# A change to a kernel

A Trainium2 kernel in raw Bass. Each change is traced through the code before it is run; then its result is given, and at the end why.

## The inputs

From the reference program:

~~~python
D_MODEL = 1024
BATCH = 1
SEQ = 512
DEPTH = 1
DEC_BATCH = 8
DEC_SEQ = 1
PAST_LEN = 4096
PAGE_SIZE = 128
W_CONF = D_MODEL // 2
CONF_K = 31
POOL_WINDOWS = (2, 4, 8, 16)
N_POOL_GROUPS = 4
W_POOL = D_MODEL // 2
POOL_GW = W_POOL // N_POOL_GROUPS
POOL_OUT_GW = D_MODEL // N_POOL_GROUPS
POOL_BUF = 15
W_SC = D_MODEL // 2
SC_K = 3
N_BRANCH = 3
SPLIT_SIZES = (W_CONF, W_CONF, W_POOL, W_SC, W_SC, W_SC, D_MODEL, D_MODEL, D_MODEL)
D_IN = 2 * W_CONF + W_POOL + 3 * W_SC + N_BRANCH * D_MODEL
N_GROUPS = 4
EXP_PER_GROUP = 4
N_EXPERTS = N_GROUPS * EXP_PER_GROUP
TOP_K_INNER = 2
D_FF_EXPERT = D_MODEL // 2
EPS = 1e-6
kernel_name = "hybrid_conv_pool_shortconv_hmoe_step"
~~~

The reference program's inputs, by name, type and shape:

~~~text
x_prompt: float32 [1, 512, 1024]
x_sample: float32 [8, 1, 1024]
state_conf: float32 [1, 8, 30, 512]
state_pool: float32 [1, 8, 15, 512]
state_sconv: float32 [1, 8, 2, 512]
c_prompt: float32 [1, 1024]
c_sample: float32 [8, 1024]
w_ada: float32 [1, 1024, 6144]
b_ada: float32 [1, 6144]
norm1_g: float32 [1, 1024]
norm2_g: float32 [1, 1024]
final_g: float32 [1024]
w_in: float32 [1, 1024, 6144]
conf_dw: float32 [1, 31, 512]
conf_dw_b: float32 [1, 512]
conf_ln_g: float32 [1, 512]
conf_ln_b: float32 [1, 512]
conf_pw: float32 [1, 512, 1024]
pool_w: float32 [1, 4, 128, 256]
pool_scale: float32 [1, 1024]
sc_dw: float32 [1, 3, 512]
sc_out: float32 [1, 512, 1024]
w_o: float32 [1, 1024, 1024]
router_g: float32 [1, 1024, 4]
router_g_b: float32 [1, 4]
router_e: float32 [1, 1024, 16]
router_e_b: float32 [1, 16]
exp_w1: float32 [1, 16, 1024, 512]
exp_w3: float32 [1, 16, 1024, 512]
exp_w2: float32 [1, 16, 512, 1024]
~~~

## The kernel

This version passes the check below. Parts that the changes do not touch are left out, as marked.

~~~python
from contextlib import ExitStack
import numpy as np
import concourse.bass as bass
from concourse import mybir
ALU = mybir.AluOpType
ACT = mybir.ActivationFunctionType
AX = mybir.AxisListType
F32 = mybir.dt.float32
F32R = mybir.dt.float32r
BF16 = mybir.dt.bfloat16
I32 = mybir.dt.int32
P = 128
D = 1024
KD = D // P
NP = 512
ND = 8
NT = NP + ND
# ... lines 18 to 20 left out
KW = W // P
# ... lines 22 to 39 left out
G_NAT = 2
G_HEAD = 4
G_GAP = 2
ITEMS = [("a", g) for g in range(G_NAT, G_HEAD)] + [("z", 0), ("z", 1)]
# ... lines 44 to 46 left out
A_AT = {g: ITEMS.index(("a", g)) for g in range(G_NAT, G_ADA - G_GAP)}
Z_AT = [ITEMS.index(("z", g)) for g in range(G_IN)]
N_HEAD = 4 * (G_HEAD - G_NAT)
# ... lines 50 to 63 left out
R_BIAS = 41
N_PARAM = 45
def trunk_step(nc, x_prompt, x_sample, state_conf, state_pool, state_sconv, c_prompt, c_sample, w_ada,
# ... lines 67 to 73 left out
    with ctx:
        def sb(name, shape, dt=F32):
            return ctx.enter_context(nc.sbuf_tensor(name, shape, dt))
        def sem(name):
            return ctx.enter_context(nc.semaphore(name))
        raw = sb("raw", [P, RAW, QUARTER])
        w_hi = sb("w_hi", [P, SPLIT, QUARTER], F32R)
        w_lo = sb("w_lo", [P, SPLIT, QUARTER], F32R)
        hT_hi = sb("hT_hi", [P, KD, NT], F32R)
        hT_lo = sb("hT_lo", [P, KD, NT], F32R)
        region_a = sb("region_a", [P, 3 * KD * NT])
        region_b = sb("region_b", [P, 13500])
        pT = sb("pT", [P, KW, N_PARAM])
        confT = sb("confT", [P, KW, ND, CK - 1])
        poolT = sb("poolT", [P, KW, ND, PB])
        sconvT = sb("sconvT", [P, KW, ND, SK - 1])
        cT = sb("cT", [P, KD, C_LO + 16], F32R)
        fold = sb("fold", [C_LO + 16, ND + 1])
        scaleT = sb("scaleT", [P, KD, ND + 1])
        shiftT = sb("shiftT", [P, KD, ND + 1])
        ident = sb("ident", [P, P])
        ones_w = sb("ones_w", [P, P])
        before = sb("before", [P, P], BF16)
        ones16 = sb("ones16", [P, P], BF16)
        sums = sb("sums", [P, 4, 2 * NTILE])
        wrouter = sb("wrouter", [P, KD, NR])
# ... lines 100 to 107 stand in the diff
        slot_i = sb("slot_i", [P, 2, NTILE], I32)
        table = sb("table", [P, 3], I32)
        kept_mark = sb("kept_mark", [1, TURN], I32)
        tile_expert = sb("tile_expert", [P, MAX_TILES], I32)
        fresh_flags = sb("fresh_flags", [P, 2, MAX_TILES], I32)
        slot_idx = sb("slot_idx", [P, 1], I32)
        slot_tokens = sb("slot_tokens", [P, LISTED], I32)
        slot_no = sb("slot_no", [P, P], I32)
        tok_parts = sb("tok_parts", [P, NTILE, 2], BF16)
        ps = ctx.enter_context(nc.psum_tensor("ps", [P, 8, 512], F32))
        def carve(region, at, *dims):
            n = int(np.prod(dims))
            v = region[:, at:at + n]
            if len(dims) == 2:
                return v.rearrange("p (a b) -> p a b", b=dims[1])
            if len(dims) == 3:
                return v.rearrange("p (a b c) -> p a b c", b=dims[1], c=dims[2])
            return v
        def slot(ring, s, k):
            return ring[:, s, :].rearrange("p (k n) -> p k n", k=k)
        def raw_place(n, turn=None):
            if n < N_APART:
                count, step = 1, TURN // RAW
                place, ready = nat_place[n], apart_ready[n]
            elif n < N_EXP:
                m = n - N_APART
                count, step = m // RAW + 1, TURN // RAW
                place = raw[:, m % RAW, :]
                ready = raw_ready[m % RAW]
            else:
                c, base = n - N_EXP, N_EXP - N_APART
                if c % TURN < RAW:
                    s = (base + c % TURN) % RAW
                    place, ready = raw[:, s, :], raw_ready[s]
                    count = (base - s + RAW - 1) // RAW + c // TURN + 1
                else:
                    place, ready = more_raw[c % TURN - RAW], more_ready[c % TURN - RAW]
                    count = c // TURN + 1
                step = 1
            return place, ready, 16 * count if turn is None else turn * (16 * step) + 16 * count
        def split_slot(n):
            return (n - (n > N_MIX)) % SPLIT
        def splits(n):
            return n + 1 - (n > N_MIX)
        x_in = carve(region_a, 0, NTILE, D)
        conf_raw = carve(region_a, 5120, 2, W)
        pool_raw = carve(region_a, 6144, W)
# ... lines 155 to 160 stand in the diff
        gates = carve(region_a, 0, 3 * KD, NT)
        x1 = carve(region_a, 0, NTILE, D)
        bvec = carve(region_a, 5120, 5, D)
        G2, FG, G1, SH2, SC2 = range(5)
        sc2_dec = carve(region_a, 10240, D)
        n2b = carve(region_a, 11264, D)
        more_raw = [region_a[:, at:at + QUARTER] for at in range(7168, 12288, QUARTER)]
        mod = region_b[0:C_LO + 16, 0:2 * D]
        xnT = carve(region_b, 4280, KD, NP)
        nat_place = [region_b[:, at:at + QUARTER] for at in (2048, 3072, 8376, 9400, 10424, 11448, 12472)]
        nat_place.append(region_a[:, 9728:9728 + QUARTER])
        UA, UB, UC = CK - 1 + NT, PB + NT, SK - 1 + NT
        ua = carve(region_b, 0, KW, UA)
        va = carve(region_b, 2200, KW, NT)
        ub = carve(region_b, 4280, KW, UB)
        pooled = carve(region_b, 6420, KW, NT)
        uc = carve(region_b, 8500, KW, UC)
        sbr = carve(region_b, 10588, KW, NT)
        squares = carve(region_b, 0, KW, NT)
        rstdT = carve(region_b, 4280, NT)
        tail = carve(region_b, 8500, 3, W)[0:40]
        h2 = [carve(region_b, at, D) for at in (0, 1024, 6144)]
        h2T = carve(region_b, 2048, KD, P)
        t_row = carve(region_b, 3072, D)
        sq_row = carve(region_b, 4096, D)
        xg = carve(region_b, 5120, D)
# ... lines 187 to 216 left out
        nat_ready = [sem(f"nat_ready{h}") for h in range(4 * G_NAT)]
# ... lines 218 to 252 left out
        modT_done = sem("modT_done")
# ... lines 254 to 258 left out
        xT_done = sem("xT_done")
        xT_out = sem("xT_out")
# ... lines 261 to 331 left out
        dve_step = sem("dve_step")
# ... lines 333 to 376 left out
        row_loads = [
            (params[R_TAPS:R_TAPS + CK, :], conf_dw[0]),
            (params[R_STAPS:R_STAPS + SK, :], sc_dw[0]),
            (params[R_CB:R_CB + 1, :], conf_dw_b),
            (params[R_LG:R_LG + 1, :], conf_ln_g),
            (params[R_LB:R_LB + 1, :], conf_ln_b),
            (params[R_N1:R_N1 + 2, :], norm1_g.rearrange("a (h c) -> (a h) c", h=2)),
            (params[R_PS:R_PS + 2, :], pool_scale.rearrange("a (h c) -> (a h) c", h=2)),
            (params[R_BIAS:R_BIAS + 4, :], b_ada[0, 0:2 * D].rearrange("(h c) -> h c", h=4)),
        ]
        state_loads = [
            (sconv_raw[0:16, :], state_sconv[0].rearrange("s r c -> (s r) c")),
            (conf_raw[0:120, 0, :], state_conf[0, 0:4].rearrange("s r c -> (s r) c")),
            (conf_raw[0:120, 1, :], state_conf[0, 4:8].rearrange("s r c -> (s r) c")),
            (pool_raw[0:120, :], state_pool[0].rearrange("s r c -> (s r) c")),
        ]
        block = ctx.enter_context(nc.Block())
        @block.sync
        def _(sp):
            ada_v = w_ada[0].rearrange("(k p) n -> p k n", p=P)
            in_v = w_in[0].rearrange("(k p) n -> p k n", p=P)
            wo_v = w_o[0].rearrange("(k p) n -> p k n", p=P)
            sp.dma_start(c_raw[0:ND, :], c_sample).then_inc(ld_c, 16)
            sp.dma_start(c_raw[ND:ND + 1, :], c_prompt).then_inc(ld_c, 16)
            def load(n, k, src):
                place, ready, _ = raw_place(n)
                sp.dma_start(place.rearrange("p (k n) -> p k n", k=k), src).then_inc(ready, 16)
            def quarter(n):
                kind, g = ITEMS[n // 4]
                k = 2 * (n % 4)
                load(n, 2, (ada_v if kind == "a" else in_v)[:, k:k + 2, g * COLS:(g + 1) * COLS])
# ... lines 408 to 419 stand in the diff
                    for dst, src in state_loads:
                        sp.dma_start(dst, src).then_inc(ld_states, 16)
                elif n == N_HEAD + RAW:
                    sp.wait_ge(ssq_ready, NTILE)
                    sp.wait_ge(turned, 2)
                    sp.wait_ge(nat_used, 4 * G_NAT)
                    sp.dma_start(mod_rest, b_ada[0, 2 * D:5 * D].partition_broadcast(ND + 1)).then_inc(ld_mod, 16)
                if n < N_APART:
                    sp.wait_ge(nat_used, n + 1)
                elif n >= RAW + N_APART:
                    sp.wait_ge(hi_done, n - RAW + 1)
                    sp.wait_ge(lo_done, n - RAW + 1)
                quarter(n)
                if n == 4 * A_AT[G_ADA - G_GAP - 1] + 4 + RAW:
                    sp.wait_ge(mod_ready, G_ADA - G_GAP - G_NAT)
                    sp.dma_start(mod_dram, mod_rest).then_inc(mod_stored, 16)
            def free(n):
                if n - RAW == N_MIX:
                    sp.wait_ge(mix_done, 11)
                else:
                    sp.wait_ge(hi_done, splits(n - RAW))
                    sp.wait_ge(lo_done, splits(n - RAW))
            free(N_MIX)
            load(N_MIX, 4, pool_w[0].rearrange("g p n -> p g n"))
            for b, w in enumerate((sc_out, conf_pw)):
# ... lines 445 to 523 left out
        def _(pe):
# ... lines 525 to 527 left out
                return pe.matmul(out, pairs[1], moving[0], start=False, stop=stop)
            def split_weights(n, k):
                return slot(w_hi, split_slot(n), k), slot(w_lo, split_slot(n), k)
            for m in range(4):
                pe.sem_inc(set_free[m], 1)
            pe.sem_inc(y_out_done, 1)
            pe.sem_inc(y_stored, 1)
            pe.wait_ge(const_ready, 2)
            pe.wait_ge(silu_c_ready, 1)
            for k in range(KD):
                t = pe.transpose(ps[:, 0, 9 * k:9 * k + 9], c_raw[0:ND + 1, k * P:(k + 1) * P], ident[0:ND + 1, 0:ND + 1])
            t.then_inc(turned, 1)
            def ada_quarter(n, bank):
                q = n % 4
                pe.wait_ge(lo_done, n + 1)
                hi, lo = split_weights(n, 2)
                for k in range(2):
                    kk = 2 * q + k
                    pe.matmul(ps[0:C_LO + 16, bank, :], cT[:, kk, :], hi[:, k, :], start=(kk == 0), stop=False)
                    m = pe.matmul(ps[0:C_LO + 16, bank, :], cT[:, kk, :], lo[:, k, :], start=False, stop=(kk == KD - 1))
                m.then_inc(quarter_used, 1)
            def turn_x(k, bank):
                for i in range(NP // P):
                    t = pe.transpose(ps[:, bank, i * P:(i + 1) * P], x_in[:, i, k * P:(k + 1) * P], ident[:, :])
                t.then_inc(xT_done, 1)
            def turn_params():
# ... lines 554 to 563 stand in the diff
                if part < 2:
                    for c in range(2):
                        for h in range(2):
                            o = 240 * c + 120 * h
                            pe.transpose(ps[:, 5, o:o + 120], conf_raw[0:120, h, (2 * part + c) * P:(2 * part + c + 1) * P], ident[0:120, 0:120])
                        t = pe.transpose(ps[:, 5, 480 + 16 * c:496 + 16 * c], sconv_raw[0:16, (2 * part + c) * P:(2 * part + c + 1) * P], ident[0:16, 0:16])
                else:
                    for c in range(KW):
                        t = pe.transpose(ps[:, 5, 120 * c:120 * c + 120], pool_raw[0:120, c * P:(c + 1) * P], ident[0:120, 0:120])
                t.then_inc(turned, 1)
            def native_quarter(h):
                g, q = h // 4, h % 4
                pe.wait_ge(nat_ready[h], 16)
                w = nat_place[h].rearrange("p (k n) -> p k n", k=2)
                for k in range(2):
                    kk = 2 * q + k
                    m = pe.matmul(ps[0:16, 5 + g, :], c_pad[:, kk, :], w[:, k, :], start=(kk == 0), stop=(kk == KD - 1))
                m.then_inc(nat_used, 1)
            def head_running(count):
                for _ in range(count):
                    pe.transpose(ps[:, 7, 0:P], ident[:, :], ident[:, :])
            def turn_mod(g, bank, at):
                if g < G_NAT:
                    pe.wait_ge(nat_out, g + 1)
                else:
                    pe.wait_ge(mod_ready, g - G_NAT + 1)
                for k in range(4):
                    o = at + 9 * k
                    part = mod[:, (4 * g + k) * P:(4 * g + k + 1) * P]
                    if g < G_NAT:
                        t = pe.transpose(ps[:, bank, o:o + 9], part[0:ND + 1, :], ident[0:ND + 1, 0:ND + 1])
                    else:
# ... lines 596 to 627 stand in the diff
                hi, lo = split_weights(n, 2)
                for m in range(4):
                    ms = slice(m * P, (m + 1) * P)
                    if q == 0:
                        pe.wait_ge(set_free[m], g + 1)
                        if m == 2 and g == 0:
                            turn_mod(3, 6, 0).then_inc(modT_done, 1)
                        elif m == 2 and ITEMS[n // 4 - 1][0] == "a":
                            pe.wait_ge(mod_ready, ITEMS[n // 4 - 1][1] - G_NAT + 1)
                        elif m == 3 and g == 0:
                            pe.wait_ge(scaleT_ready, 2)
                    for k in range(2):
                        kk = 2 * q + k
                        if g == 0 and m == 0:
                            pe.wait_ge(hT_lo_done, kk + 2 + kk // 4)
                        first, final = kk == 0, kk == KD - 1
                        for w, x, start, stop in ((hi, hT_hi, first, False), (hi, hT_lo, False, False), (lo, hT_hi, False, final)):
                            for h in range(2):
                                mm = pe.matmul(ps[:, 2 * m + h, 0:HT], w[:, k, ms], x[:, kk, h * HT:(h + 1) * HT], start=start, stop=stop)
                    if q == 3 and m < 3:
                        mm.then_inc(z_done, 1)
                mm.then_inc(quarter_used, 1)
            for i in range(G_HEAD - G_NAT, len(ITEMS)):
                kind, g = ITEMS[i]
                if kind == "a":
                    pe.wait_ge(set_free[2], 1 + sum(at < i for at in Z_AT))
                    if g - G_HEAD < 3:
                        turn_states(g - G_HEAD)
                for q in range(4):
                    if kind == "a":
                        ada_quarter(4 * i + q, 4)
# ... lines 659 to 678 left out
            for c in range(KW):
                pe.transpose(ps[0:38, 2 * s, c * P:(c + 1) * P], ua[:, c, UA - 38:UA], ident[:, :])
                t = pe.transpose(ps[0:23, 2 * s + 1, c * P:(c + 1) * P], ub[:, c, UB - 23:UB], ident[:, :])
# ... lines 682 to 684 left out
            for c in range(KW):
                t = pe.transpose(ps[0:10, 2 * s, c * P:(c + 1) * P], uc[:, c, UC - 10:UC], ident[:, :])
# ... lines 687 to 710 left out
            def w_o_part(out, i, q, k, w):
                n = rows(i)
                hi, lo = w
                kk = MERGE_ORDER[2 * q + k]
                x = (hT_hi[:, kk, i * P:i * P + n], hT_lo[:, kk, i * P:i * P + n])
                return three(out, x, (hi[:, k, :], lo[:, k, :]), q == 0 and k == 0, q == 3 and k == 1)
# ... lines 717 to 737 left out
            def router_turn(i):
# ... lines 739 to 742 left out
                for k in range(KD):
                    t = pe.transpose(ps[:, (i, 7)[k // 4], (k % 4) * P:(k % 4) * P + n], h2[i % 3][0:n, k * P:(k + 1) * P], ident[0:n, 0:n])
# ... lines 745 to 795 left out
            def turn_rows(j):
                pe.wait_ge(xg_ready, 16 * j + 16)
                for k in range(KD):
                    t = pe.transpose(ps[:, 2 + k // 4, (k % 4) * P:(k % 4 + 1) * P], xg[:, k * P:(k + 1) * P], ident[:, :])
# ... lines 800 to 806 left out
            def up(c, j, bank, x=(xgT_hi, xgT_lo), quarters=range(4)):
                for q in quarters:
                    n = N_EXP + c + q
                    pe.wait_ge(lo_done, TURN * j + splits(n))
                    hi, lo = split_weights(n, 2)
                    for k in range(2):
                        kk = 2 * q + k
                        mm = three(ps[:, bank, :], (x[0][:, kk, :], x[1][:, kk, :]), (hi[:, k, :], lo[:, k, :]), kk == 0, kk == KD - 1)
# ... lines 815 to 824 left out
            def turn_product(j):
                pe.wait_ge(act_ready, j + 1)
                for k in range(KF):
                    t = pe.transpose(ps[:, 6, k * P:(k + 1) * P], act_t[:, k * P:(k + 1) * P], ident[:, :])
                t.then_inc(actT_done, 1)
            pe.wait_ge(xg_ready, 16)
            for kk in range(KD):
                t = pe.transpose(ps[:, 2 + kk // 4, (kk % 4) * P:(kk % 4 + 1) * P], xg[:, kk * P:(kk + 1) * P], ident[:, :])
# ... lines 833 to 875 left out
            def turn_shares(i):
                n = rows(i)
                out = ps[:, 0, i * P:(i + 1) * P] if i < NP // P else ps[:, 2, 0:P]
                for k in range(2):
                    mm = pe.matmul(out, in_last[0:n, k * NTILE + i, :], ident[0:n, :], start=(k == 0), stop=(k == 1))
# ... lines 881 to 899 left out
                for h in range(2):
                    if i == 0:
                        pe.wait_ge(y_out_done, last + 2 + h)
                    mm = pe.matmul(ps[:, bank + h, :], from_last[:, i * P:(i + 1) * P], y_t[:, h * COLS:(h + 1) * COLS], start=(i in END_EARLY), stop=True)
                mm.then_inc(rows_summed, 1)
        @block.scalar
        def _(act):
            steps = [0]
            def link(ins):
                steps[0] += 1
                ins.then_inc(act_step, 1)
                act.wait_ge(act_step, steps[0])
            def hi(n, turn=None):
                place, ready, count = raw_place(n, turn)
                act.wait_ge(ready, count)
                if splits(n) > SPLIT or turn is not None:
                    act.wait_ge(quarter_used, splits(n) - SPLIT if turn is None else turn * TURN + (splits(n) - SPLIT))
                act.activation(w_hi[:, split_slot(n), :], place, ACT.Copy).then_inc(hi_done, 1)
            act.wait_ge(ld_c, 32)
            act.activation(c_raw[0:ND + 1, :], c_raw[0:ND + 1, :], ACT.Silu).then_inc(silu_c_ready, 1)
            for dst, src in row_loads:
                act.dma_start(dst, src).then_inc(ld_rows, 16)
            act.wait_ge(turned_out, 1)
            act.activation(cT[:, :, 0:16], c_pad, ACT.Copy).then_inc(cT_split, 1)
            act.wait_ge(sums_ready, 1)
            act.activation(sums[:, 2, NTILE:NTILE + 1], sums[:, 1, NTILE:NTILE + 1], ACT.Sqrt).then_inc(act_warm, 1)
# ... lines 926 to 932 stand in the diff
                    act.wait_ge(ssq_ready, n)
                act.activation(square_junk[0:rows(i), :], x_in[0:rows(i), i, :], ACT.Square, accum_out=sums[0:rows(i), 0, i:i + 1]).then_inc(ssq_ready, 1)
            act.wait_ge(ms_ready, 1)
            act.activation(sums[:, 2, 0:NTILE], sums[:, 1, 0:NTILE], ACT.Sqrt).then_inc(root_ready, 1)
            def turned_x(k):
                act.wait_ge(xT_done, k + 1)
                act.activation(xnT[:, k, :], ps[:, k % 4, :], ACT.Copy).then_inc(xT_out, 1)
            def input_sampled(half):
                act.wait_ge(scaleT_ready, half + 1)
                act.wait_ge(hT_raw, half + 1)
                ks = slice(4 * half, 4 * half + 4)
# ... lines 944 to 958 stand in the diff
            hi(7)
            act.wait_ge(xT_out, KD)
            input_sampled(0)
            input_prompt(0)
            hi(8)
            input_prompt(1)
            input_prompt(2)
            input_prompt(3)
            hi(9)
            input_sampled(1)
            for k in range(4, KD):
                input_prompt(k)
            hi(10)
            hi(11)
            for n in range(N_HEAD + 4, N_HEAD + 7):
                hi(n)
            act.dma_start(wrouter[:, :, 0:NG], router_g[0].rearrange("(k p) n -> p k n", p=P)).then_inc(ld_router, 16)
            act.dma_start(wrouter[:, :, NG:NR], router_e[0].rearrange("(k p) n -> p k n", p=P)).then_inc(ld_router, 16)
            act.dma_start(rbias[:, 0:NG], router_g_b[0].partition_broadcast(P)).then_inc(ld_router, 16)
            act.dma_start(rbias[:, NG:NR], router_e_b[0].partition_broadcast(P)).then_inc(ld_router, 16)
            act.dma_start(conf_s[0, :, 0:CK - 2, :], state_conf[0, :, 1:CK - 1, :]).then_inc(out_stored, 16)
            act.dma_start(pool_s[0, :, 0:PB - 1, :], state_pool[0, :, 1:PB, :]).then_inc(out_stored, 16)
            act.dma_start(sconv_s[0, :, 0:SK - 2, :], state_sconv[0, :, 1:SK - 1, :]).then_inc(out_stored, 16)
            act.wait_ge(pads_ready, 1)
            for i in range(G_HEAD - G_NAT, len(ITEMS)):
# ... lines 984 to 1006 left out
                for n in range(4 * i + 7, min(4 * i + 11, N_MIX)):
                    hi(n)
# ... lines 1009 to 1012 left out
            hi(N_MIX + 1)
# ... lines 1014 to 1028 left out
            for q in range(2, 5):
                hi(N_MIX + q)
            act.wait_ge(ms_ready, 2)
            act.activation(tmp_b[:, 0:NT], tmp_a[:, 0:NT], ACT.Sqrt).then_inc(root_ready, 1)
            for c in range(KW + 1):
                if c < KW:
                    act.wait_ge(normed, c + 1)
                    act.activation(va[:, c, :], va[:, c, :], ACT.Silu, bias=pT[:, c, R_LB:R_LB + 1], scale=pT[:, c, R_LG:R_LG + 1]).then_inc(branch_a, 1)
# ... lines 1037 to 1039 left out
            for q in range(5, 9):
                hi(N_MIX + q)
            for p, j in enumerate(MERGE_ORDER):
# ... lines 1043 to 1046 left out
                if p in (0, 2, 3):
                    hi(N_WO + (p + 1) // 2)
            hi(N_WO + 3)
# ... lines 1050 to 1061 left out
            for q in range(4, 8):
                hi(N_WO + q)
            def his(first, end, j=None):
                for c in range(first, end):
                    hi(N_EXP + c, j)
# ... lines 1067 to 1078 left out
            def turned_h2(i):
# ... lines 1080 to 1083 left out
                for half, bank in ((0, i), (1, 7)):
                    out = act.activation(h2T[:, 4 * half:4 * half + 4, 0:n],
# ... lines 1086 to 1169 left out
            for i in range(1, 4):
                for k in range(2):
                    act.activation(diag[:, 2 * (i - 1) + k, :], ident[:, :], ACT.Copy, scale=share_part[:, k, i:i + 1]).then_inc(diag_ready, 1)
# ... lines 1173 to 1197 left out
        def _(pool):
            pool.memset(ident[:, :], 0.0).then_inc(pool_chain, 1)
# ... lines 1200 to 1206 left out
            pool.affine_select(out=ident[:, :], in_=ident[:, :], compare_op=ALU.not_equal, fill=1.0, base=0,
# ... lines 1208 to 1260 left out
        def _(dve):
            steps = [0]
            def link(ins, signal=None, value=0):
                if signal is None:
                    steps[0] += 1
                ins.then_inc(dve_step if signal is None else signal, 1)
                dve.wait_ge(dve_step if signal is None else signal, steps[0] if signal is None else value)
# ... lines 1268 to 1278 left out
            for t in range(NTILE):
                dve.memset(tok_parts[0:rows(t), t, 0:1], float(t))
            dve.wait_ge(const_ready, 2)
            for t in range(NTILE):
                dve.tensor_copy(tok_parts[0:rows(t), t, 1:2], tok_id[0:rows(t), 0:1])
            def rest(out, whole, first):
                return dve.tensor_tensor(out, whole, first.bitcast(F32), ALU.subtract)
            def lo(n, turn=None):
                count = splits(n) if turn is None else turn * TURN + splits(n)
                dve.wait_ge(hi_done, count)
                rest(w_lo[:, split_slot(n), :], raw_place(n)[0], w_hi[:, split_slot(n), :]).then_inc(lo_done, 1)
            dve.memset(cT[:, :, 16:C_LO].bitcast(F32), 0.0)
            link(dve.memset(small[:, :], 0.0))
            dve.wait_ge(turned, 1)
            link(dve.tensor_copy(c_pad[:, :, 0:ND + 1], ps[:, 0, 0:9 * KD].rearrange("p (k s) -> p k s", s=9)), turned_out, 1)
            dve.wait_ge(cT_split, 1)
            rest(cT[:, :, C_LO:C_LO + 16], c_pad, cT[:, :, 0:16]).then_inc(cT_split, 1)
            dve.tensor_tensor(fold[:, :], ident[0:C_LO + 16, 0:ND + 1], ident[0:C_LO + 16, C_LO:C_LO + ND + 1], ALU.add).then_inc(fold_ready, 1)
            def mod_group(g):
                cols = mod[:, g * COLS:(g + 1) * COLS] if g < G_HEAD else mod_rest[:, (g - G_HEAD) * COLS:(g - G_HEAD + 1) * COLS]
                dve.wait_ge(quarter_used, 4 * A_AT[g] + 4)
                if g < G_HEAD:
                    dve.tensor_copy(cols, ps[0:C_LO + 16, (4, 7)[g - G_NAT], :]).then_inc(mod_ready, 1)
                    return
                bank = 4
                link(dve.tensor_tensor(cols, ps[0:ND + 1, bank, :], cols, ALU.add))
# ... lines 1305 to 1313 stand in the diff
                    dve.tensor_copy(confT[:, 2 * part:2 * part + 2, :, :].rearrange("p c s r -> p (c s r)"), ps[:, 5, 0:480])
                    dve.tensor_copy(sconvT[:, 2 * part:2 * part + 2, :, :].rearrange("p c s r -> p (c s r)"), ps[:, 5, 480:512])
                else:
                    dve.tensor_copy(poolT[:, :, :, :], ps[:, 5, 0:480].rearrange("p (c s r) -> p c s r", c=KW, s=ND))
            def mean_squares():
                dve.wait_ge(ssq_ready, NTILE)
# ... lines 1320 to 1335 stand in the diff
                ks = slice(4 * half, 4 * half + 4)
                link(dve.tensor_tensor(dec_in[:, ks, :], xsT[:, ks, :], scaleT[:, ks, 0:ND], ALU.mult))
                dve.tensor_tensor(dec_in[:, ks, :], dec_in[:, ks, :], shiftT[:, ks, 0:ND], ALU.add).then_inc(hT_raw, 1)
            def sampled_rest(half):
                ks = slice(4 * half, 4 * half + 4)
                dve.wait_ge(hT_hi_done, 5 * half + 1)
                dve.wait_ge(hT_raw, half + 1)
                rest(hT_lo[:, ks, NP:NT], dec_in[:, ks, :], hT_hi[:, ks, NP:NT]).then_inc(hT_lo_done, 1)
            def prompt_sum(k):
                dve.wait_ge(xT_out, k + 1)
                if k >= 2:
                    dve.wait_ge(hT_lo_done, k + (k - 2) // 4)
                dve.tensor_scalar((tmp_a, tmp_b)[k % 2][:, 0:NP], xnT[:, k, :], scaleT[:, k, ND:ND + 1], shiftT[:, k, ND:ND + 1], ALU.mult, ALU.add).then_inc(hT_sum, 1)
            def prompt_rest(k):
# ... lines 1350 to 1371 stand in the diff
            mod_group(3)
            for k in range(2, 4):
                prompt_sum(k)
                prompt_rest(k)
            lo(9)
            scale_out(1)
            sampled_input(1)
            prompt_sum(4)
            sampled_rest(1)
            prompt_rest(4)
            for k in range(5, KD):
                prompt_sum(k)
                prompt_rest(k)
            lo(10)
            lo(11)
            lo(N_HEAD + 4)
            lo(N_HEAD + 5)
            dve.memset(ua[:, :, 0:CK - 1], 0.0)
            dve.memset(ub[:, :, 0:PB], 0.0)
            dve.memset(uc[:, :, 0:SK - 1], 0.0).then_inc(pads_ready, 1)
            dve.wait_ge(ld_mod, 16)
            def glu():
                for m in range(4):
                    dve.wait_ge(set_free[m], 1 + 2)
                    dve.tensor_tensor(ua[:, m, CK - 1:UA], ua[:, m, CK - 1:UA], sig[:, m % 2, :], ALU.mult).then_inc(z_dve, 1)
            def taps(t):
                for c in range(KW):
                    w = pT[:, c, R_TAPS + t:R_TAPS + t + 1]
# ... lines 1400 to 1402 left out
                    else:
                        dve.wait_ge(z_dve, c + 1)
                        dve.tensor_scalar(va[:, c, 0:NP], ua[:, c, 0:NP], w, pT[:, c, R_CB:R_CB + 1], ALU.mult, ALU.add).then_inc(conv_step, 1)
            def conv_sampled():
                prod = confT[:, :, :, :]
                for c in range(KW):
                    s = dve.tensor_tensor(prod[:, c, :, :], confT[:, c, :, :], pT[:, c:c + 1, 0:CK - 1].broadcast_to([P, ND, CK - 1]), ALU.mult)
                link(s)
                va_d, ua_d = va[:, :, NP:NT], ua[:, :, CK - 1 + NP:UA]
                dec = small[:, 64:96].rearrange("p (c s) -> p c s", c=KW)
                link(dve.tensor_reduce(va_d, prod, AX.X, ALU.add))
                link(dve.tensor_tensor(dec, ua_d, pT[:, :, CK - 1:CK].broadcast_to([P, KW, ND]), ALU.mult))
                link(dve.tensor_tensor(va_d, va_d, dec, ALU.add))
                dve.tensor_tensor(va_d, va_d, pT[:, :, R_CB:R_CB + 1].broadcast_to([P, KW, ND]), ALU.add).then_inc(conv_ready, 1)
            def pooling(g):
# ... lines 1418 to 1426 left out
                link(dve.tensor_tensor(small[:, 0:w - 1], tot[:, 0:w - 1], rcount[:, 0:w - 1], ALU.mult))
                link(dve.tensor_tensor(out[:, 0:w - 1], small[:, 0:w - 1], tok[:, 0:w - 1], ALU.subtract))
                tok, out, tot = ub[:, g, PB + NP:UB], pooled[:, g, NP:NT], small[:, 32:40]
# ... lines 1430 to 1437 left out
            def short_conv(m):
                dve.wait_ge(set_free[m], 1 + 6)
                tap = [pT[:, m, R_STAPS + t:R_STAPS + t + 1] for t in range(SK)]
# ... lines 1441 to 1450 left out
            for n in range(N_HEAD + 6, N_MIX):
# ... lines 1452 to 1457 left out
                lo(n)
# ... lines 1459 to 1483 left out
            for j in range(KD):
                s = unit(3 + j)
                dve.scalar_tensor_tensor(split(gates[:, KD + j, :]), halves(s), pT[:, j % 4, R_PS + j // 4:R_PS + j // 4 + 1], split(gates[:, KD + j, :]), ALU.mult, ALU.mult).then_inc(set_free[s], 1)
            lo(N_MIX + 1)
# ... lines 1488 to 1491 left out
            lo(N_MIX + 2)
            lo(N_MIX + 3)
# ... lines 1494 to 1508 left out
            lo(N_MIX + 4)
            for t in range(2, 2 * KD):
# ... lines 1511 to 1513 left out
                if t >= 3 and t % 2:
                    lo(N_MIX + 4 + t // 2)
            for p in range(4, KD):
                merged_rest(p)
            lo(N_WO + 3)
# ... lines 1519 to 1524 left out
            for q in range(4, 8):
                lo(N_WO + q)
# ... lines 1527 to 1533 left out
            def los(first, end, j=None):
                for c in range(first, end):
                    lo(N_EXP + c, j)
# ... lines 1537 to 1592 left out
            def first_of(eq, rank_tmp, out):
                link(dve.tensor_tensor(rank_tmp, eq, rank4[:, None, :].broadcast_to(T5), ALU.mult))
                link(dve.tensor_reduce(col1[:, :, 0], rank_tmp, AX.X, ALU.max))
                link(dve.tensor_tensor(out, rank_tmp, col1[:, :, 0:1].broadcast_to(T5), ALU.is_equal))
# ... lines 1597 to 1599 left out
            link(dve.tensor_tensor(eq4, glog, group_max.broadcast_to(T5), ALU.is_equal))
# ... lines 1601 to 1604 left out
            link(dve.tensor_tensor(w44, e44, gone[:, :, :, None].broadcast_to([P, NTILE, NG, EG]), ALU.mult))
            link(dve.tensor_reduce(sel, work16.rearrange("p t (g j) -> p t j g", g=NG), AX.X, ALU.add))
            link(dve.tensor_reduce(col1[:, :, 2], sel, AX.X, ALU.max))
            link(dve.tensor_tensor(eq4, sel, first_max.broadcast_to(T5), ALU.is_equal))
# ... lines 1609 to 1611 left out
            link(dve.tensor_tensor(eq4, sel, next_max.broadcast_to(T5), ALU.is_equal))
            first_of(eq4, tmp4, one_b)
            link(dve.tensor_tensor(eq4, one_a, one_b, ALU.add))
            link(dve.tensor_tensor(onehot_both[:, :, :].rearrange("p t (g j) -> p t g j", g=NG), gone[:, :, :, None].broadcast_to([P, NTILE, NG, EG]),
                                   eq4[:, :, None, :].broadcast_to([P, NTILE, NG, EG]), ALU.mult), onehot_ready, 1)
            dve.tensor_tensor(gdiff, glog, group_max.broadcast_to(T5), ALU.subtract).then_inc(diff_ready, 1)
# ... lines 1618 to 1621 left out
            dve.tensor_tensor(first_row, first_slot[:, :, None].broadcast_to([P, NTILE, P]),
                              first_no[:, None, :].broadcast_to([P, NTILE, P]), ALU.is_equal).then_inc(first_marked, 1)
            for one, oh in ((one_a, onehot[:, 0]), (one_b, onehot[:, 1])):
                dve.tensor_tensor(oh.rearrange("p t (g j) -> p t g j", g=NG), gone[:, :, :, None].broadcast_to([P, NTILE, NG, EG]),
                                  one[:, :, None, :].broadcast_to([P, NTILE, NG, EG]), ALU.mult).then_inc(onehots_ready, 1)
# ... lines 1627 to 1638 left out
            link(dve.tensor_tensor(ended, ends[:, None, :].broadcast_to([P, MAX_TILES, NE]), tile_f[:, :, None].broadcast_to([P, MAX_TILES, NE]), ALU.is_le))
# ... lines 1640 to 1648 left out
            link(dve.scalar_tensor_tensor(slotbase, start[:, None, :].broadcast_to([P, NTILE, NE]), float(P),
                                          ps[:, 7, 0:NTILE * NE].rearrange("p (t e) -> p t e", e=NE), ALU.mult, ALU.add))
            dve.wait_ge(onehots_ready, 2)
            link(dve.tensor_tensor(onehot, onehot, slotbase[:, None, :, :].broadcast_to([P, 2, NTILE, NE]), ALU.mult))
            link(dve.tensor_reduce(slot_f, onehot, AX.X, ALU.add))
            slots = slot_f.rearrange("p k t -> p (k t)")
            link(dve.tensor_tensor(begun[:, :, :], slots[:, :, None].broadcast_to([P, CHOICES, LISTED + 1]),
                                   tile_start[:, None, :].broadcast_to([P, CHOICES, LISTED + 1]), ALU.is_ge))
            link(dve.tensor_reduce(slot_tile, begun[:, :, 1:], AX.X, ALU.add))
            link(dve.scalar_tensor_tensor(slot_row, slot_tile, -float(P), slots, ALU.mult, ALU.add))
            dve.tensor_tensor(in_row, slot_row[:, :, None].broadcast_to([P, CHOICES, P]),
                              slot_no_f[:, None, :].broadcast_to([P, CHOICES, P]), ALU.is_equal).then_inc(tokens_marked, 1)
# ... lines 1661 to 1665 left out
            for k in range(2):
                cs = slice(k * NTILE, (k + 1) * NTILE)
                dve.tensor_tensor(tile_parts[:, cs, :, :], in_tile[:, cs, None, :].broadcast_to([P, NTILE, 2, LISTED]),
                                  tok_parts[:, :, :, None].broadcast_to([P, NTILE, 2, LISTED]), ALU.mult).then_inc(tokens_marked, 1)
# ... lines 1670 to 1805 left out
~~~

## The check

Each version is built for the chip and then run in the instruction-level simulator with its race detector on. The run must end, and the outputs must be finite and agree with the reference within bounds. A version can fail by a data race, a semaphore race, a deadlock, NaN or inf, wrong values, a read of memory that it has not written, or a refusal by the build. The simulator fills memory that was never written with NaN and refuses most reads of bytes that still belong to an earlier tile. The race detector takes semaphore waits and drains, with what follows from them, as order. Queue order serves between TensorE's matmuls and transposes, except in the row-tile case below; on another engine it does not order a compute instruction's write after an earlier compute instruction's read, whatever the distance. It also counts as data races, when nothing orders them, two engines on one PSUM bank and 32-partition quadrant, reads included; two matmuls from different row tiles of one tiling mode into one bank and quadrant; and two Pool instructions in which different Q7 cores both read or both write the same 16 partitions, the cores being counted from each operand's start partition. A wait on an engine's compute instruction covers its earlier compute instructions. Most reads of SBUF or PSUM bytes last written under another tensor's name are refused, padding included.

## Change 1, to the kernel above

~~~diff
--- before.py
+++ after.py
@@ -100,8 +100,6 @@
         rbias = sb("rbias", [P, NR])
         small = sb("small", [P, 128])
         c_pad = small[:, 0:16 * KD].rearrange("p (k s) -> p k s", k=KD)
-        dec_in = small[:, 0:64].rearrange("p (k s) -> p k s", k=KD)
-        xsT = small[:, 64:128].rearrange("p (k s) -> p k s", k=KD)
         onehot_both = sb("onehot_both", [P, NTILE, NE], BF16)
         tok_id = sb("tok_id", [P, 1], I32)
         tile_no = sb("tile_no", [P, LISTED + 1], I32)
@@ -155,6 +153,8 @@
         sconv_raw = carve(region_a, 6656, W)
         c_raw = carve(region_a, 7168, D)
         square_junk = carve(region_a, 8192, D)
+        dec_in = carve(region_a, 8192, KD, ND)
+        xsT = carve(region_a, 8256, KD, ND)
         params = carve(region_a, 9216, W)[0:N_PARAM]
         zeros = carve(region_a, 7168, D)
         mod_rest = region_a[0:ND + 1, 8320:8320 + 3 * D]
@@ -408,12 +408,12 @@
             def native(h):
                 g, k = h // 4, 2 * (h % 4)
                 sp.dma_start(nat_place[h].rearrange("p (k n) -> p k n", k=2), ada_v[:, k:k + 2, g * COLS:(g + 1) * COLS]).then_inc(nat_ready[h], 16)
-            for h in range(6):
+            for h in range(3):
                 native(h)
             sp.dma_start(x_in[0:ND, 4, :], x_sample.rearrange("b t d -> (b t) d")).then_inc(x_landed[4], 16)
             for i in range(NP // P):
                 sp.dma_start(x_in[:, i, :], x_prompt[0, i * P:(i + 1) * P, :]).then_inc(x_landed[i], 16)
-            for h in range(6, 4 * G_NAT):
+            for h in range(3, 4 * G_NAT):
                 native(h)
             for n in range(N_MIX):
                 if n == N_HEAD + 4:
@@ -554,10 +554,11 @@
                 pe.wait_ge(ld_rows, 16 * len(row_loads))
                 for c in range(KW):
                     cs = slice(c * P, (c + 1) * P)
-                    t = pe.transpose(ps[:, 1, c * N_PARAM:(c + 1) * N_PARAM], params[:, cs], ident[0:N_PARAM, 0:N_PARAM])
+                    t = pe.transpose(ps[:, 7, c * N_PARAM:(c + 1) * N_PARAM], params[:, cs], ident[0:N_PARAM, 0:N_PARAM])
                 t.then_inc(turned, 1)
+            def turn_sampled():
                 for k in range(KD):
-                    t = pe.transpose(ps[:, 0, 256 + 8 * k:264 + 8 * k], x_in[0:ND, 4, k * P:(k + 1) * P], ident[0:ND, 0:ND])
+                    t = pe.transpose(ps[:, 7, 256 + 8 * k:264 + 8 * k], x_in[0:ND, 4, k * P:(k + 1) * P], ident[0:ND, 0:ND])
                 t.then_inc(xT_done, 1)
             def turn_states(part):
                 pe.wait_ge(ld_states, 16 * len(state_loads))
@@ -596,32 +597,35 @@
                         t = pe.matmul(ps[:, bank, o:o + 9], part, fold[:, :], start=True, stop=True)
                 return t
             pe.wait_ge(turned_out, 1)
-            for h in range(6):
+            for h in range(3):
                 native_quarter(h)
             head_running(28)
-            for h in range(6, 4 * G_NAT):
+            turn_params()
+            for h in range(3, 5):
                 native_quarter(h)
             pe.wait_ge(xn_ready, NTILE)
             for k in range(4):
                 turn_x(k, k)
+            native_quarter(5)
+            for k in range(4, KD):
+                pe.wait_ge(xT_out, k - 3)
+                turn_x(k, k - 4)
+            turn_sampled()
+            native_quarter(6)
+            native_quarter(7)
             pe.wait_ge(cT_split, 2)
             ada_quarter(0, 4)
             ada_quarter(1, 4)
-            for k in range(4, KD):
-                pe.wait_ge(xT_out, k - 3)
-                turn_x(k, k - 4)
+            pe.wait_ge(xT_out, KD)
+            turn_mod(0, 0, 0)
+            turn_mod(1, 0, 36).then_inc(modT_done, 1)
             ada_quarter(2, 4)
             ada_quarter(3, 4)
-            pe.wait_ge(xT_out, KD)
-            turn_params()
             ada_quarter(4, 7)
-            ada_quarter(5, 7)
             pe.wait_ge(fold_ready, 1)
-            for g in range(3):
-                t = turn_mod(g, 0, 36 * g)
-            t.then_inc(modT_done, 1)
-            ada_quarter(6, 7)
-            ada_quarter(7, 7)
+            turn_mod(2, 1, 0).then_inc(modT_done, 1)
+            for n in range(5, N_HEAD):
+                ada_quarter(n, 7)
             def z_quarter(g, q):
                 n = 4 * Z_AT[g] + q
                 pe.wait_ge(lo_done, n + 1)
@@ -926,7 +930,6 @@
             def native_out(g):
                 act.wait_ge(nat_used, 4 * g + 4)
                 act.activation(mod[0:ND + 1, g * COLS:(g + 1) * COLS], ps[0:ND + 1, 5 + g, :], ACT.Copy).then_inc(nat_out, 1)
-            native_out(0)
             for n, i in enumerate((4, 0, 1, 2, 3)):
                 act.wait_ge(x_landed[i], 16)
                 if n:
@@ -944,15 +947,16 @@
                 act.activation(hT_hi[:, ks, NP:NT], dec_in[:, ks, :], ACT.Copy).then_inc(hT_hi_done, 1)
             def input_prompt(k):
                 act.activation(hT_hi[:, k, 0:NP], xnT[:, k, :], ACT.Identity, bias=shiftT[:, k, ND:ND + 1], scale=scaleT[:, k, ND:ND + 1]).then_inc(hT_hi_done, 1)
-            hi(0)
-            hi(1)
+            native_out(0)
             for k in range(4):
                 turned_x(k)
-            native_out(1)
+            hi(0)
+            for k in range(4, KD):
+                turned_x(k)
+            hi(1)
             hi(2)
             hi(3)
-            for k in range(4, KD):
-                turned_x(k)
+            native_out(1)
             hi(4)
             hi(5)
             hi(6)
@@ -1305,9 +1309,10 @@
                 dve.tensor_tensor(cols, ps[C_LO:C_LO + ND + 1, bank, :], cols, ALU.add).then_inc(mod_ready, 1)
             def params_out():
                 dve.wait_ge(turned, 2)
-                dve.tensor_copy(pT[:, :, :], ps[:, 1, 0:KW * N_PARAM].rearrange("p (c r) -> p c r", c=KW))
+                dve.tensor_copy(pT[:, :, :], ps[:, 7, 0:KW * N_PARAM].rearrange("p (c r) -> p c r", c=KW))
+            def sampled_out():
                 dve.wait_ge(xT_done, KD + 1)
-                link(dve.tensor_copy(xsT, ps[:, 0, 256:320].rearrange("p (k s) -> p k s", k=KD)))
+                link(dve.tensor_copy(xsT, ps[:, 7, 256:320].rearrange("p (k s) -> p k s", k=KD)))
             def states_out(part):
                 dve.wait_ge(turned, 3 + part)
                 if part < 2:
@@ -1320,16 +1325,17 @@
                 dve.tensor_scalar(sums[:, 1, 0:NTILE], sums[:, 0, 0:NTILE], 1.0 / D, EPS, ALU.mult, ALU.add).then_inc(ms_ready, 1)
             def norm_root():
                 rsqrt(sums[:, 1, 0:NTILE], sums[:, 2, 0:NTILE], sums[:, 3, 0:NTILE], sums[:, 2, 0:NTILE], 1)
+            def shift_out():
+                dve.wait_ge(modT_done, 1)
+                for h in range(2):
+                    dve.tensor_tensor(shiftT[:, 4 * h:4 * h + 4, :], ps[:, 0, 36 * h:36 * h + 36].rearrange("p (k s) -> p k s", s=9),
+                                      pT[:, :, R_BIAS + h:R_BIAS + h + 1].broadcast_to([P, KW, ND + 1]), ALU.add)
             def scale_out(half):
-                dve.wait_ge(modT_done, half + 1)
+                dve.wait_ge(modT_done, half + 2)
                 ks = slice(4 * half, 4 * half + 4)
                 def row(r):
                     return pT[:, :, r + half:r + half + 1].broadcast_to([P, KW, ND + 1])
-                if half == 0:
-                    for h in range(2):
-                        dve.tensor_tensor(shiftT[:, 4 * h:4 * h + 4, :], ps[:, 0, 36 * h:36 * h + 36].rearrange("p (k s) -> p k s", s=9),
-                                          pT[:, :, R_BIAS + h:R_BIAS + h + 1].broadcast_to([P, KW, ND + 1]), ALU.add)
-                turned_scale = ps[:, 0, 72:108] if half == 0 else ps[:, 6, 0:36]
+                turned_scale = ps[:, 6, 0:36] if half else ps[:, 1, 0:36]
                 link(dve.tensor_tensor(scaleT[:, ks, :], turned_scale.rearrange("p (k s) -> p k s", s=9), row(R_BIAS + 2), ALU.add))
                 link(dve.scalar_tensor_tensor(scaleT[:, ks, :], scaleT[:, ks, :], 1.0, row(R_N1), ALU.add, ALU.mult), scaleT_ready, half + 1)
             def sampled_input(half):
@@ -1350,22 +1356,27 @@
                 dve.wait_ge(hT_sum, k + 1)
                 dve.wait_ge(hT_hi_done, k + 2 + k // 4)
                 rest(hT_lo[:, k, 0:NP], (tmp_a, tmp_b)[k % 2][:, 0:NP], hT_hi[:, k, 0:NP]).then_inc(hT_lo_done, 1)
+            params_out()
             mean_squares()
             norm_root()
             for t in range(NTILE):
                 dve.tensor_scalar(x_in[0:rows(t), t, :], x_in[0:rows(t), t, :], sums[0:rows(t), 3, t:t + 1], None, ALU.mult).then_inc(xn_ready, 1)
-            for n in range(5):
-                lo(n)
-            params_out()
+            lo(0)
+            sampled_out()
+            lo(1)
+            lo(2)
+            lo(3)
+            shift_out()
+            lo(4)
             mod_group(2)
             lo(5)
-            lo(6)
-            lo(7)
             scale_out(0)
             sampled_input(0)
             prompt_sum(0)
+            lo(6)
             sampled_rest(0)
             prompt_rest(0)
+            lo(7)
             lo(8)
             prompt_sum(1)
             prompt_rest(1)
~~~

### Trace

1. Hunks in order.
- `dec_in`, `xsT` leave `small`.
- They become region_a 8192..8256 and 8256..8320.
- SP: natives split 3/5 around the x loads, was 6/2 (`nat_ready`).
- PE `turn_params`: bank 1 to bank 7; `turn_sampled` split off, bank 7 columns 256..320 (`turned`, `xT_done`).
- PE head reordered; `turn_mod(0)` and `(1)` to bank 0, `(2)` to bank 1; `modT_done` gets one more increment.
- ACT: `native_out(0)` and `(1)` later, `hi(0)` between `turned_x(3)` and `turned_x(4)`, `hi(1..3)` after `turned_x(7)`.
- DVE: `params_out` reads bank 7; `sampled_out` and `shift_out` are new; `scale_out` waits for `half + 2` and reads bank 1 or 6.
- DVE order: `params_out` first, `lo(6)` and `lo(7)` after `prompt_sum(0)`.

2. New space. `c_raw` ends at 8192 and `mod_rest` starts at 8320, so the 128 columns fit between them. `square_junk` covers 8192..9216 and ACT writes it five times. Can a Square land after DVE writes `xsT`? `mean_squares` does `dve.wait_ge(ssq_ready, NTILE)` before `sampled_out`, so no. The carve has the tensor's own name, and every byte of `xsT` is written by the linked copy before `sampled_input` reads it; `dec_in` is written before ACT reads it, through `hT_raw`.

3. Can a later writer hit `dec_in` too early? `gates` covers 24*520 = 12480 columns, including 8192..8320. Gates come from z results. For g = 0, m = 0, PE waits for `hT_lo_done` >= `kk + 2 + kk // 4`, which is 10 at kk = 7. The ten increments are two of `sampled_rest` and eight of `prompt_rest`. Thus `sampled_rest(1)` is finished, and it waited for `hT_hi_done` >= 6, which covers ACT's read. A consumer of z output follows both reads. The `mod_rest` DMA starts at 8320 and touches neither buffer.

4. `c_pad` stays in `small`, which is now read as late as `native_quarter(7)`. The old `dec_in` write there would have collided; the new one does not. The next printed writers of `small` are `conv_sampled` and `pooling`, far behind the native quarters.

5. Native buffers. `xnT` is region_b 4280..8376; native places are 2048..4096, 8376..13496 and region_a 9728..10752; `mod` is 0..2048. ACT may write `xnT` while natives 5 to 7 are live, without overlap. `params` ends at 9728. SP refills place n only after `nat_used` >= n+1, and PE still issues h = 0..7 in order.

6. Bank 7. PE: `head_running`, `turn_params`, `turn_sampled`, `ada_quarter(4, 7)`. Does `turn_sampled` write while DVE reads the parameters? PE first waits for `xn_ready` >= NTILE, whose increments come after `params_out` on DVE; a wait covers earlier instructions. Does `ada_quarter(4)` write while `sampled_out` reads? `ada_quarter(1)` waits for `lo_done` >= 2, and `lo(1)` stands after `sampled_out`. Both are ordered. `head_running` before `turn_params` is TensorE queue order, all rows starting at 0.

7. Counts. `turned` is 1 for c and 2 for params, as waited. `xT_done` is 8 after k = 7 and 9 after `turn_sampled`; `sampled_out` waits for KD + 1 = 9. `modT_done` is 1 after g = 0 and 1, 2 after g = 2, 3 after `turn_mod(3, 6, 0)`; the waits are 1, 2 and 3. Any use in left-out lines is not visible.

8. Banks 0 to 3. `turn_x(k)` for k = 4..7 waits for `xT_out` >= k-3, so ACT has read bank k-4. `turn_mod(0, 0, 0)` follows `xT_out` >= 8. `shift_out` reads bank 0 after `modT_done` 1; meanwhile PE writes banks 4, 7 and 1 but not 0. `scale_out(0)` reads bank 1 after `modT_done` 2. The next PE writes to banks 0 and 1 are z0, m = 0, behind `hT_lo_done` >= 2, after both reads on DVE. The Trainium skill's PSUM page asks for guarding by bank and quadrant, and this does so.

9. Banks 4 to 6. The native groups accumulate in 5 and 6 with `start` only at kk = 0; the transposes put between them go to other banks, so no zero region is cleared. The same holds for ada 0..3 in bank 4 with `turn_mod(0/1)` between, and ada 4..7 in bank 7 with `turn_mod(2)` in bank 1. `native_out(1)` reads bank 6 after `nat_used` >= 8; PE reuses 6 in `turn_mod(3)`, after waiting for `nat_out` >= 2. z0 m = 2 writes bank 5, likewise after `nat_out`, and bank 4, after `mod_ready`.

10. Deadlock, first part. PE natives 0..2 and params need only loads. DVE `params_out` then proceeds, then the norms. PE natives 3 and 4, `turn_x(0..3)`. ACT `native_out(0)` needs `nat_used` 4: met. `turned_x(0..3)` release PE; `hi(0)` needs load 0, which needs `nat_used` 1. `turned_x(4..7)` finish, PE does `turn_sampled` and natives 6, 7. DVE: `lo(0)`, `sampled_out`, `lo(1)`. PE: ada 0, ada 1.

11. Does `turn_mod(1)` wait in a circle? It needs `nat_out` 2, behind `hi(3)`. `hi(3)` needs `quarter_used` >= 4 - SPLIT if positive; PE has already given 2, so SPLIT >= 2 suffices. SPLIT is left out. At SPLIT = 1, `hi(3)` would want 3 and PE would be stuck. Whether SPLIT is 1 can be tested on the old order: ACT issued `hi(2)` and `hi(3)` before `turned_x(4)`, while PE's `turn_x(4)` stood after ada 0 and 1. With SPLIT = 1, old `hi(3)` would want 3 quarters, but ada 2 stood behind `xT_out` >= 4 and `turn_x(4..7)`, and `turn_x(7)` needs only `xT_out` 4, after which ada 2 runs. So this part of the old order does not exclude 1.

12. Old PE needed `pe.wait_ge(xT_out, KD)` only after ada 3, but ada 2 came after `turn_x(7)`, whose `xT_out` 4 was given before `native_out(1)`. So 1 stays formally open in this part; yet `split_weights` with one slot would defeat the ring whose modulus is `SPLIT`, and the name and the `>` test fit a multi-slot ring. This is a small residual.

13. Deadlock, second part. DVE: `lo(2)`, `lo(3)`, `shift_out` (needs `modT_done` 1, given before ada 2), `lo(4)`. `lo(3)` needs only `hi(3)`. PE: ada 2, 3, 4. DVE `mod_group(2)` waits for `quarter_used` >= 4, then gives `mod_ready` 1, so `turn_mod(2)` runs and gives 2. `lo(5)` stands before `scale_out(0)`; `hi(5)` wants 6 - SPLIT, at most 5 used. Fine.

14. Moved `lo(7)`. `sampled_rest(0)` waits for ACT `input_sampled(0)`, after `hi(7)`. `hi(7)` wants 8 - SPLIT used; `lo(6)` stands earlier, so ada 6 completes and 7 are available. Then `prompt_rest(0)`, `lo(7)`, ada 7, `hi(8)` (9 - SPLIT <= 8), `lo(8)`, `mod_group(3)` with `quarter_used` 8. No circle.

15. `prompt_sum(0)` writes `tmp_a` before `lo(6)` and `lo(7)`. Could `tmp_a` lie over an unread quarter? Its definition is in lines left out, so this cannot be settled. The printed uses during the branch phase, with region_a full of gates and region_b used to 12668, leave no room for two 520-column rows in them.

16. Same-engine RAW. `shift_out` reads `pT`: PE's `modT_done` follows PE's wait on `xn_ready`, so `params_out` is complete. `shiftT` is read by `sampled_input(0)` after `scale_out`'s linked wait, which covers the earlier writes; ACT gets it through `scaleT_ready`. Both `xsT` halves are read after their link.

17. Weighing. The riskiest new access is `dec_in`/`xsT` over `square_junk`, closed by `dve.wait_ge(ssq_ready, NTILE)`; next the shared bank 7, closed by `xn_ready` and `lo_done` 2. What remains is the unseen SPLIT and `tmp_a`. The forecast is that the version passes.

Verdict before the run: it passes the check (chance of passing: 87 in 100).

### Result

The version passed the check. It also gave the right result on a Trainium2 chip.

## Why change 1 passed

A near version failed with a data race:

~~~text
RaceCondition: Single-core race (core 0)
WRITE(small) without proper synchronization with prior op READ(small) which is PE instruction #93, but this WRITE is only synchronized with PE instructions through #92.
Prior Instruction I-1003 :  PE Matmult wait:S[nat_ready6]>=16 out=[dt.float32@ps_set+3072:[[4096, 16], [1, 512]]] in=[dt.float32@region_b_set+12472:[[13500, 128], [1, 512]], dt.float32@small_set+64:[[128, 128], [1, 16]]] start_tensor_calc=False stop_tensor_calc=False tile_size=(128, 32) tile_position=(0, 0) 
[cut]
~~~

From that version to this one:

~~~diff
--- before.py
+++ after.py
@@ -101,6 +101,4 @@
         small = sb("small", [P, 128])
         c_pad = small[:, 0:16 * KD].rearrange("p (k s) -> p k s", k=KD)
-        dec_in = small[:, 0:64].rearrange("p (k s) -> p k s", k=KD)
-        xsT = small[:, 64:128].rearrange("p (k s) -> p k s", k=KD)
         onehot_both = sb("onehot_both", [P, NTILE, NE], BF16)
         tok_id = sb("tok_id", [P, 1], I32)
@@ -156,4 +154,6 @@
         c_raw = carve(region_a, 7168, D)
         square_junk = carve(region_a, 8192, D)
+        dec_in = carve(region_a, 8192, KD, ND)
+        xsT = carve(region_a, 8256, KD, ND)
         params = carve(region_a, 9216, W)[0:N_PARAM]
         zeros = carve(region_a, 7168, D)
~~~

The version holds because the sampled-token scratch no longer lies on `c_pad`. `c_pad` fills all 128 columns of `small`, and `native_quarter` reads it as stationary operand. PE now issues `turn_sampled()` before `native_quarter(6)` and `native_quarter(7)`. DVE's `sampled_out` waits only for `dve.wait_ge(xT_done, KD + 1)`, which `turn_sampled` satisfies, so its write of `xsT` is unordered against those two quarters.

In the near version `xsT` was `small[:, 64:128]`. The message names the read: `nat_ready6`, operand `small_set+64`, which is `c_pad[:, 4, :]` (2 * 2 + 0 = 4, times 16 columns). The write is ordered only through PE #92, likely the last transpose of `turn_sampled`; the message does not print the writer, which is likely the `xsT` copy.

The line that prevents this is `xsT = carve(region_a, 8256, KD, ND)`. Its new bytes lie under `square_junk`, whose five ACT writes are closed by `dve.wait_ge(ssq_ready, NTILE)`, and they end at 8320, where `mod_rest` starts. The rule, a write must be ordered after an earlier read on another engine, comes from the message and the check. The chip pass is a separate run of this version; the near version on a chip is not run.

The trace in hindsight. Step 4 met the real hazard, but blamed the wrong buffer: "The old `dec_in` write there would have collided". Old `dec_in` was columns 0..64, `c_pad` kk 0..3, last read by `native_quarter(5)`; its first write follows `modT_done` 2, which PE gives after `native_quarter(7)`. The colliding write is `xsT`, columns 64..128, kk 4..7. Step 17 then ranked `square_junk` first and left the `c_pad` overlap out.

Steps 11 and 12 rested on the unprinted `SPLIT`; the pass shows that no deadlock follows. Step 15 guessed where `tmp_a` lies; the pass shows no race or wrong value there. The other counts recompute.

To carry over. When transposes or a copy move ahead of matmuls on PE, check whether the buffer that the released engine writes overlaps an operand of the PE instructions now issued after the increment, here `xsT` over the upper half of `c_pad`.
